# A change to a kernel

A Trainium2 kernel in raw Bass. Each change is traced through the code before it is run; then its result is given, and at the end why.

## The inputs

From the reference program:

~~~python
D_MODEL = 1024
BATCH = 1
SEQ = 512
DEPTH = 2
N_HEADS = 16
HEAD_DIM = 64
A_HEADS = 8
B_HEADS = 8
MOBA_BLOCK = 256
MOBA_TOPK = 3
MOBA_Q_CHUNK = 64
IDX_HEADS = 16
IDX_DIM = 64
DSA_TOPK_MAX = 256
DSA_Q_CHUNK = 128
DILATED_PATTERNS = ((128, 1), (512, 4), (2048, 16))
REL_BUCKETS = 32
REL_MAX_DIST = 128
D_FF = 2816
CONV_WIDTH = 3
RMS_EPS = 1e-6
DEPTH_2 = 1
CTX_LEN = 256
GRID_W = 64
BRANCH_WIDTH = 512
N_BRANCH = 3
A_KV_HEADS = 2
WINDOW = 128
B_KV_HEADS = 2
C_HEADS = 4
C_DK = 128
C_DV = 128
CHUNK = 64
BLOCK = 128
CONV_W = 3
ROPE_THETA = 10000.0
AXIS_ROPE_DIM = HEAD_DIM // 2
N_MOD = 6
EPS = 1e-6
NEG_BIG = -1e30
PROJ_SIZES = (A_HEADS * HEAD_DIM, A_KV_HEADS * HEAD_DIM, A_KV_HEADS * HEAD_DIM,
              B_HEADS * HEAD_DIM, B_KV_HEADS * HEAD_DIM, B_KV_HEADS * HEAD_DIM,
              C_HEADS * C_DK, C_HEADS * C_DK, C_HEADS * C_DK, C_HEADS * C_DV, C_HEADS * C_DV,
              N_BRANCH * D_MODEL)
PROJ_WIDTH = sum(PROJ_SIZES)
def setup_inputs(seed=0):
    out = dict(first_inputs(seed))
    for name, value in second_inputs(seed + 1).items():
        if name != "x":
            out[name + "_2"] = value
    return out
def setup_inputs(seed=0):
    import zlib
    import numpy as np
    out = dict(_drawn_inputs(seed))
    spreads = {}
    factors = {'idx_k_norm': 4.696,
     'attn_norm': 2.96,
     'final_norm': 2.809,
     'ctx_2': 4.4,
     'b_mod_2': 2.826,
     'norm_mix_2': 7.284,
     'norm_ffn_2': 9.971,
     'sink_a_2': 8.0,
     'qn_b_2': 8.0,
     'kn_b_2': 8.0,
     'gn_c_2': 8.0,
     'b_dw_2': 23.633}
    for name, (base, spread) in spreads.items():
        noise = np.random.default_rng([zlib.crc32(name.encode()), seed]).standard_normal(out[name].shape)
        drawn = base * np.exp(spread * noise) if base else spread * noise
        out[name] = jnp.asarray(drawn.astype(out[name].dtype))
    for name, factor in factors.items():
        out[name] = (out[name] * factor).astype(out[name].dtype)
    return out
~~~

## The kernel

This version passes the check below. Parts that the changes do not touch are left out, as marked.

~~~python
import math
from contextlib import ExitStack
import numpy as np
import concourse.bass as bass
from concourse import mybir
F = mybir.dt.float32
R = mybir.dt.float32r
U8 = mybir.dt.uint8
ALU = mybir.AluOpType
ACT = mybir.ActivationFunctionType
AX = mybir.AxisListType
S = 512
# ... lines 13 to 83 left out
    def up(self, step, by=1):
        self.n += by
        self.value[step] = self.n
        return self.sem, by
    def at(self, step):
        return self.sem, 0 if self.counting else self.value[step]
class Nothing:
# ... lines 91 to 94 left out
    max = match_replace = dma_start = preload_act_table_set = then_inc = wait_ge = skip
class Lane:
    def __init__(self, do):
        self.do, self.seen = do, {}
    def wait_ge(self, sem, value):
        if self.seen.get(id(sem), 0) < value:
            self.do.wait_ge(sem, value)
            self.seen[id(sem)] = value
# ... lines 103 to 106 left out
def build_in(nc, t, out, ctx):
    signals = []
    def signal(name):
        signals.append(Signal(ctx.enter_context(nc.semaphore(name))))
        return signals[-1]
# ... lines 112 to 125 left out
    psum = ctx.enter_context(nc.psum_tensor("psum", [128, 4096], F))
    ps = [psum[:, i * 1024:i * 1024 + 1024] for i in range(4)]
    bank = [psum[:, i * 512:i * 512 + 512] for i in range(8)]
# ... lines 129 to 204 left out
    yc = sb("yc", [128, 4, S])
# ... lines 206 to 208 left out
    qts = [sb("qt0", [128, S])]
# ... lines 210 to 212 left out
    nothing = sb("nothing", [128, 1])
# ... lines 214 to 276 left out
    d_x, d_cn, d_sm = several("d_x", 4), signal("d_cn"), signal("d_sm")
    d_raw = several("d_raw", NR)
    d_rel, d_oh, d_mrow, d_toep = signal("d_rel"), signal("d_oh"), signal("d_mrow"), signal("d_toep")
    d_tm, d_mod = several("d_tm", 4), several("d_mod", 4)
    d_ctx, d_band, d_dec, d_lm, d_out = (signal(f"d_{x}") for x in ("ctx", "band", "dec", "lm", "out"))
    d_rope, d_park, d_back = several("d_rope", 2), signal("d_park"), several("d_back", 4)
    w_hi, w_lo, gemm = signal("w_hi"), signal("w_lo"), signal("gemm")
    ev_a, ev_v = signal("ev_a"), signal("ev_v")
    eps_s, x_s, sq_s, ss_v, ss_p, tot = (signal(x) for x in ("eps_s", "x_s", "sq_s", "ss_v", "ss_p", "tot"))
    rs_ln, rs_s, hf_s, hh_s, hs_s, hl_v, hl_p = (
        signal(x) for x in ("rs_ln", "rs_s", "hf_s", "hh_s", "hs_s", "hl_v", "hl_p"))
    tab, tab_v = signal("tab"), signal("tab_v")
    ik_sq, ik_mm, ik_ln, ik_rs, ik_k, ik_t, ik_w = (
        signal(x) for x in ("ik_sq", "ik_mm", "ik_ln", "ik_rs", "ik_k", "ik_t", "ik_w"))
    sc_mm, sc_rl, sc_acc, tk_s = signal("sc_mm"), signal("sc_rl"), signal("sc_acc"), signal("tk_s")
    vt_mm, vt_c = signal("vt_mm"), signal("vt_c")
    at_b = signal("at_b")
    at_s, at_bz, at_i, at_m, at_x, at_r, at_p, at_t, at_c, at_pv, at_fh, at_low = (
        signal("at_" + x) for x in ("s", "bz", "i", "m", "x", "r", "p", "t", "c", "pv", "fh", "low"))
    ah_p = signal("ah_p")
    up_s, rt_mm, rt_c = signal("up_s"), signal("rt_mm"), signal("rt_c")
    cv_a, cv_v, sg_a, sg_p, gh_s, gl_s = (signal(x) for x in ("cv_a", "cv_v", "sg_a", "sg_p", "gh_s", "gl_s"))
    sg2, sgv = signal("sg2"), signal("sgv")
    d_c, mo_c, mo_v = several("d_c", 2), signal("mo_c"), signal("mo_v")
    bl, rr_mm, rr_a = signal("bl"), signal("rr_mm"), signal("rr_a")
    rp_mm, rp_u, rp_c, rp_d = (signal(x) for x in ("rp_mm", "rp_u", "rp_c", "rp_d"))
    hn_s, hn_mm, hn_ln, hn_rs, hn_x = (signal(x) for x in ("hn_s", "hn_mm", "hn_ln", "hn_rs", "hn_x"))
    t6_mm, t6_c = signal("t6_mm"), signal("t6_c")
    g_k, g_fa, g_fv, g_fe, g_lt, g_lh, g_ll = (signal("g_" + x) for x in ("k", "fa", "fv", "fe", "lt", "lh", "ll"))
    g_kt, g_cu, g_e, g_kd, g_dc, g_E, g_kv, g_st = (
        signal("g_" + x) for x in ("kt", "cu", "e", "kd", "dc", "E", "kv", "st"))
    g_zi, g_zm, g_cp, g_qa, g_w1, g_w2, g_pm, g_o = (
# ... lines 309 to 316 stand in the diff
        name = units[n][0]
        return KTS[name], (16 if name == "wi" else 128)
    apart = {at["up2", 22]: 0, at["up2", 1]: 1, at["up2", 23]: 2}
# ... lines 320 to 340 left out
    def ac_high(ac, n):
        if n < len(units):
# ... lines 343 to 347 left out
            ac.do.activation(flat_of(wHb, n), flat_of(rawb, n), ACT.Copy).then_inc(*w_hi.up(n))
# ... lines 349 to 353 left out
    def pe_steps(pe, n, parts, group):
        H, L, kt = tiles_of(wHb, n), tiles_of(wLb, n), size(n)[0]
        pe.wait_ge(*low_at(n))
        for k in range(kt):
            for high, low, o, ready in parts:
                ready(k)
                pe.do.matmul(o, H[:, k, :], high(k), start=k == 0, stop=False)
                pe.do.matmul(o, H[:, k, :], low(k), start=False, stop=False)
                ins = pe.do.matmul(o, L[:, k, :], high(k), start=False, stop=k == kt - 1)
            if k == kt - 1:
                ins.then_inc(*gemm.up(n))
            if k % group == group - 1:
                yield
    def pe_unit(pe, n, *parts):
        for _ in pe_steps(pe, n, parts, size(n)[0]):
# ... lines 369 to 375 left out
    def h_part(pe, z, o):
        high, low, ready = norm_ready(pe, z, (hH, hL))
        return high, low, o, ready
# ... lines 379 to 398 left out
    def ac_scale(ac, z, n, to=rs):
# ... lines 400 to 573 left out
    def layer_order(a):
        if a.layer == 1:
            out_ = [("ticks", 24)]
            per = [(3, 3)] * 28 + [(2, 2)] * 6 + [(0, 0)]
            last = 8 + 32
        else:
            out_ = [("ticks", 80)]
# ... lines 581 to 588 left out
    def follow(a, ticks, steps, index=None, keep=None):
        for what, n in layer_order(a):
# ... lines 591 to 603 left out
    def pe_fill(pe, layer):
        def turn(x):
            pe.wait_ge(*ev_a.at(x.n))
# ... lines 607 to 638 left out
    def ac_fill(ac, layer):
# ... lines 640 to 648 left out
        for x in fill[layer]:
# ... lines 650 to 655 left out
            if x.kind == "qi":
                if x.c % 2:
                    ac.wait_ge(*gemm.at(x.n))
                    ac.do.activation(turned(qi(x.c)), in_blocks(x.bank), ACT.Copy).then_inc(*ev_a.up(x.n))
# ... lines 660 to 663 left out
            elif x.kind == "v":
# ... lines 665 to 669 left out
                ac.do.activation(hf[x.c % 2][:], x.bank, ACT.Copy).then_inc(*ev_a.up(x.n))
# ... lines 671 to 772 left out
    def pe_index(pe, n):
        i, c, W = index_item(n)
        pe.wait_ge(*ik_k.at(0))
        pe.wait_ge(*(ev_v, ev_a)[c % 2].at(at["we", 1 + c]))
# ... lines 777 to 826 left out
    wide_n = 32
    def wide_at(s):
        return s // 16, s % 16 // 4, s % 4
    def wide_parts(s, u):
        g, _, i = wide_at(s)
# ... lines 832 to 860 left out
    def pe_wide(pe):
        for s in range(wide_n + 2):
            if s < wide_n:
# ... lines 864 to 866 left out
                else:
                    pe.wait_ge(*ev_a.at(unit2("q", 0, 2)))
# ... lines 869 to 874 left out
                else:
                    pe.wait_ge(*ev_a.at((at["win", 4], "ctx")))
# ... lines 877 to 904 left out
            if 1 <= s <= wide_n:
# ... lines 906 to 908 left out
            if 1 <= s <= wide_n:
# ... lines 910 to 912 left out
    def ac_wide_turn(ac, s, n):
        k = wide_turns.index((s, n))
        w_ = len(wide_groups(s)[n])
        ac.wait_ge(*at_t.at(("wide", s, n)))
        if s:
            ac.wait_ge(*at_pv.at(("wide", s - 1)))
        ac.do.activation(PU[:, 4 * n:4 * n + w_, :], bank[5 + k % 2][:, :128 * w_].rearrange("p (e n) -> p e n", n=128),
                         ACT.Copy).then_inc(*at_c.up(("wide", s, n)))
    def ac_wide(ac):
        for s in range(wide_n + 2):
            if s < wide_n:
                g, c, i = wide_at(s)
                lo, hi = g, 1 + wide_width(s)
                for u in range(2):
                    h = 8 * g + 2 * c + u
# ... lines 928 to 934 stand in the diff
            if 1 <= s <= wide_n:
                for n in range(2, len(wide_groups(s - 1))):
                    ac_wide_turn(ac, s - 1, n)
            if s == wide_n:
                ac.wait_ge(*at_t.at(("wide", s - 2, 2)))
                ac_forget(ac, 0, 0)
            if s >= 2 and (s - 2) % 4 == 3:
                q = s - 2
                g, c, _ = wide_at(q)
                ac.wait_ge(*at_pv.at(("wide", q)))
                for key in [("q", 1, i) for i in range(4)] if g else [("k", 0), ("k", 1)]:
                    ac.wait_ge(*rp_mm.at(key))
                    ac.wait_ge(*rp_c.at(key))
                ac.do.activation(mixed2[:, 4 * g + c, :], bank[7], ACT.Copy).then_inc(*at_fh.up(("wide", q // 4)))
            yield
    def ve_wide(ve):
        for s in range(wide_n + 2):
            if s < wide_n:
                g, c, i = wide_at(s)
                W = wide_width(s)
                ve.wait_ge(*at_s.at(("wide", s)))
                ve.wait_ge(*d_band.at(0))
                if s >= 2:
                    ve.wait_ge(*at_t.at(("wide", s - 2, len(wide_groups(s - 2)) - 1)))
                else:
                    ve.wait_ge(*t6_mm.at(1))
                for u in range(2):
                    h = 8 * g + 2 * c + u
                    sink = sc1[:, 40 + c + 4 * u:41 + c + 4 * u]
                    if g == 0:
                        ve.do.tensor_copy(SP[:, s % 2, u, 0:1], sink).then_inc(*at_i.up(("wide", s, u)))
                    bias = nothing[:, 0:1].to_broadcast([128, W]) if g else band[:, 128:640] if i == 0 else band[:, 0:W]
                    o = wide_parts(s, u)[1]
                    ve.do.tensor_tensor_reduce(SP[:, s % 2, u, 1:1 + W], psum[:, o:o + W], bias, 1.0, BIG if g else sink,
                                               ALU.add, ALU.min, mn[:, h:h + 1, i]).then_inc(*at_m.up(("wide", s, u)))
            yield
            if s < wide_n:
                g, c, i = wide_at(s)
                W = wide_width(s)
                h = 8 * g + 2 * c
                ve.wait_ge(*at_x.at(("wide", s, 0)))
                ve.wait_ge(*at_x.at(("wide", s, 1)))
                dcol = den[:, h:h + 2, i]
                ve.do.reciprocal(dcol, dcol).then_inc(*at_r.up(("wide", s)))
                ve.wait_ge(*at_r.at(("wide", s)))
                for u in range(2):
                    p_ = SP[:, s % 2, u, 1:1 + W]
                    ve.do.tensor_scalar(p_, p_, den[:, h + u:h + u + 1, i], None, ALU.mult).then_inc(*at_p.up(("wide", s, u)))
            elif s == wide_n:
# ... lines 984 to 992 stand in the diff
            self.key, self.layer, self.n = key, layer, 32
        def end_of(self, s):
# ... lines 995 to 1037 left out
    def ac_pairs(ac, a):
        for s in range(35):
# ... lines 1040 to 1050 left out
            if (p := a.end_of(s - 2)) is not None:
                ac.wait_ge(*at_pv.at((a.key, p)))
                ac.do.activation(in_blocks(mixH[:, p, :]), turned(bank[6 + p % 2]), ACT.Copy).then_inc(*at_fh.up((a.key, p)))
            if 1 <= s <= 32:
# ... lines 1055 to 1059 left out
                ac.do.activation(PT[:, :, 0:i + 1, i * 128:i * 128 + 128],
                                 ps[2].rearrange("p (u b n) -> p u b n", u=2, b=4)[:, :, 0:i + 1, :],
                                 ACT.Copy).then_inc(*at_c.up((a.key, q)))
# ... lines 1063 to 1131 left out
    def po_masked(po, a):
        steps = [s for s in range(32) if is_masked(a, s)]
        for k, s in enumerate(steps):
            i = s % 4
            W = 128 * (i + 1)
            for u in range(2):
# ... lines 1138 to 1140 left out
                if k:
                    po.wait_ge(*at_m.at((a.key, steps[k - 1], u)))
# ... lines 1143 to 1165 left out
    def po_squares(po, z, m, n=S):
# ... lines 1167 to 1209 left out
    def ffn_free(lane, layer):
# ... lines 1211 to 1219 left out
        else:
            lane.wait_ge(*gemm.at(at["wout", 7]))
            lane.wait_ge(*m_l.at(7))
            lane.wait_ge(*x_s.at(("wout", 7)))
    def pe_ffn(pe, layer):
        up, down, z = f"up{layer}", f"dn{layer}", normed[layer]
# ... lines 1226 to 1229 left out
        for half in range(2):
# ... lines 1231 to 1251 left out
            for m in range(8):
# ... lines 1253 to 1260 left out
                steps = pe_steps(pe, at[down, half * 8 + m], [(tiles(gH), tiles(gL), bank[4 + m % 3], ready)], 1)
# ... lines 1262 to 1297 left out
    def pe_first_units(pe):
        pe.wait_ge(*m_v.at((7, 2)))
# ... lines 1300 to 1305 left out
        for n, _ in ns:
# ... lines 1307 to 1317 left out
    def ac_ffn(ac, layer):
        up, down, z = f"up{layer}", f"dn{layer}", normed[layer]
# ... lines 1320 to 1336 left out
        for half in range(2):
            for j in range(HALF):
# ... lines 1339 to 1358 left out
                ac.do.activation(sg[q][:], cg_[q][:], ACT.Silu).then_inc(*sg_a.up((layer, n)))
# ... lines 1360 to 1362 left out
                ac.do.activation(gH[:, j, :], sg[q][:], ACT.Copy).then_inc(*gh_s.up((layer, n)))
                if n == 1:
                    for r_ in range((2, 1, 0)[layer]):
                        ac.wait_ge(*d_c[r_].at(layer))
                        ac.do.activation(cbc[r_][:], cbc[r_][:], ACT.Silu).then_inc(*mo_c.up((layer, r_)))
# ... lines 1368 to 1414 left out
    def ve_ffn(ve, layer, scale=None):
        up, down, z = f"up{layer}", f"dn{layer}", normed[layer]
# ... lines 1417 to 1421 left out
        else:
            ve.wait_ge(*m_p.at((7, 2)))
# ... lines 1424 to 1492 left out
    def ve_context(ve, m):
        if m == 0:
            ffn1_hidden_done(ve)
            ve.wait_ge(*mod_last(23))
            ve.do.scalar_tensor_tensor(gc, modT[:, 8:16, 1], 1.0, M("mix2"), ALU.add, ALU.mult).then_inc(*bl.up("gc"))
# ... lines 1498 to 1530 left out
        up, down = f"up{layer}", f"dn{layer}"
# ... lines 1532 to 1573 left out
    def unit2(kind, g, c):
        return at["win", {"q": (0, 6)[g] + c, "k": (4, 10)[g], "v": (5, 11)[g]}[kind]]
# ... lines 1576 to 1582 left out
    def rope_source(lane, key):
        if key[1] == 0:
            lane.wait_ge(*ev_a.at(unit2(key[0], 0, key[2] if key[0] == "q" else 0)))
# ... lines 1586 to 1593 left out
    def ve_rope(ve, key):
# ... lines 1595 to 1598 left out
        else:
            ve.wait_ge(*hl_v.at(("mix2", 6)))
            ve.wait_ge(*hl_v.at(("mix2", 7)))
# ... lines 1602 to 1617 left out
    def ac_head_square(ac, key):
        src, _, _, squares, _, _ = head_rows(key)
        ac.do.activation(squares, src, ACT.Square).then_inc(*hn_s.up(key))
    def pe_head_sum(pe, key):
        _, _, _, squares, _, b = head_rows(key)
        pe.wait_ge(*hn_s.at(key))
        pe.do.matmul(b, C("blk"), squares, start=True, stop=True).then_inc(*hn_mm.up(key))
    def ac_head_log(ac, key):
        _, _, _, _, factor, b = head_rows(key)
        ac.wait_ge(*hn_mm.at(key))
        ac.do.activation(factor, b, ACT.Ln, scale=1.0 / 64, bias=eps_t[:, 0:1]).then_inc(*hn_ln.up(key))
# ... lines 1629 to 1631 left out
        ac.do.activation(factor, factor, ACT.Exp, scale=-0.5).then_inc(*hn_rs.up(key))
    def ve_head(ve, key):
        src, _, gain, _, factor, _ = head_rows(key)
# ... lines 1635 to 1656 left out
    def pe_block2(pe):
# ... lines 1658 to 1671 left out
                    pe_tile(pe, n, h_part(pe, "mix2", bank[2 * i]), k, k == KD - 1)
        pe.wait_ge(*ev_a.at((ns[0], "ctx")))
        for k, _ in enumerate(pe_steps(pe, unit2("v", 1, 0), [h_part(pe, "mix2", bank[0]), c_part(pe, bank[1][:, :CTX])], 1)):
# ... lines 1675 to 1677 left out
            elif k == 4:
                pe.wait_ge(*ev_a.at((ns[2], "ctx")))
# ... lines 1680 to 1684 left out
        for k, _ in enumerate(pe_steps(pe, unit2("q", 0, 0), [h_part(pe, "mix2", bank[6])], 1)):
            if k == 3:
                pe.wait_ge(*ev_a.at((unit2("v", 1, 0), "ctx")))
                pe.wait_ge(*t6_c.at((0, 1)))
                pe_turn6(pe, 1, vtmp[1], 4, 5)
        for k, _ in enumerate(pe_steps(pe, unit2("q", 0, 1), [h_part(pe, "mix2", bank[0])], 1)):
# ... lines 1691 to 1694 left out
        for k, _ in enumerate(pe_steps(pe, unit2("q", 0, 2), [h_part(pe, "mix2", bank[2])], 1)):
# ... lines 1696 to 1700 left out
        for k, _ in enumerate(pe_steps(pe, unit2("q", 0, 3), [h_part(pe, "mix2", bank[1])], 1)):
            if k == 3:
                pe.wait_ge(*ev_a.at(unit2("q", 0, 0)))
                pe_rope(pe, ("q", 0, 2))
    def ac_evict2(ac, kind, g, c):
# ... lines 1706 to 1712 left out
        ac.do.activation(to, bank[b], ACT.Copy).then_inc(*ev_a.up(n))
        ac.do.activation(to_ctx, bank[b + 1][:, :CTX], ACT.Copy).then_inc(*ev_a.up((n, "ctx")))
    def ac_query(ac, g, c, b):
        n = unit2("q", g, c)
        ac.wait_ge(*gemm.at(n))
        if g:
            ac.wait_ge(*rp_mm.at(("q", 0, c)))
            ac.wait_ge(*rp_c.at(("q", 0, c)))
        ac.do.activation(qtmp[c], bank[b], ACT.Copy, scale=(-0.125, 1.0)[g]).then_inc(*ev_a.up(n))
    def ac_block2(ac):
# ... lines 1723 to 1729 left out
        for k in range(KD):
            ac.wait_ge(*hf_s.at(("mix2", k)))
            ac.do.activation(hH[:, k, :], hf[k % 2][:], ACT.Identity, bias=shift_x(k)).then_inc(*hh_s.up(("mix2", k)))
# ... lines 1733 to 1735 left out
        ac.wait_ge(*ev_a.at(unit2("k", 1, 0)))
        ac_head_square(ac, "kx")
        ac.wait_ge(*ev_a.at((unit2("k", 1, 0), "ctx")))
        ac_head_square(ac, "kc")
        ac_evict2(ac, "v", 1, 0)
        ac_high(ac, unit2("v", 1, 0) + 3)
# ... lines 1742 to 1748 left out
        for c in range(4):
            ac_query(ac, 0, c, (6, 0, 2, 1)[c])
            ac_high(ac, unit2("q", 0, c) + 3)
    def ve_block2(ve):
        ve.wait_ge(*mod_last(47))
        ve.do.scalar_tensor_tensor(gm, modT[:, 8:16, 0], 1.0, M("mix2"), ALU.add, ALU.mult).then_inc(*bl.up("gm"))
# ... lines 1755 to 1763 left out
        def part_low(k):
            ve.wait_ge(*hh_s.at(("mix2", k)))
            ve.do.scalar_tensor_tensor(hL[:, k, :], hf[k % 2][:], shift_x(k), hH[:, k, :].bitcast(F), ALU.add,
                                       ALU.subtract).then_inc(*hl_v.up(("mix2", k)))
        for k in range(KD):
            ve.wait_ge(*x_s.at((("dn1", 1), k)))
            if k >= 2:
                ve.wait_ge(*hl_v.at(("mix2", k - 2)))
            ve.do.scalar_tensor_tensor(hf[k % 2][:], xt(k), sc1[:, 48 + k:49 + k], rr[:], ALU.mult,
                                       ALU.mult).then_inc(*hf_s.up(("mix2", k)))
# ... lines 1774 to 1776 left out
        for y in front2:
            ve_low(ve, unit2(*y) + 3)
        ve_rope(ve, ("k", 0))
        ve_turn6(ve, 0, [y[:, :, :] for y in avR], 4, 5)
        ve_low(ve, unit2("v", 1, 0) + 3)
        ve_turn6(ve, 1, [y[:, :, :] for y in bvR], 4, 5)
        ve_low(ve, unit2("q", 0, 0) + 3)
        ve_rope(ve, ("q", 0, 0))
        ve_low(ve, unit2("q", 0, 1) + 3)
        ve_head(ve, "kx")
        ve_head(ve, "kc")
        ve_stream(ve, 0, 3)
        ve_rope(ve, ("q", 0, 1))
        ve_rope(ve, ("k", 1))
        ve_low(ve, unit2("q", 0, 2) + 3)
        ve_stream(ve, 3, 6)
        ve_rope(ve, ("q", 0, 2))
        ve_low(ve, unit2("q", 0, 3) + 3)
        ve_stream(ve, 6, 8)
    def ve_stream(ve, a, b):
        ve.wait_ge(*rs_s.at("end1"))
        for k in range(a, b):
            ve.do.scalar_tensor_tensor(xt(k), xt(k), M("final", k, k + 1), rs[:], ALU.mult,
                                       ALU.mult).then_inc(*x_s.up(("fin1", k)))
    def po_block2(po):
# ... lines 1802 to 1804 left out
    def sp_block2(sp):
# ... lines 1806 to 1810 left out
        for y in front2 + units2:
            sp_raw(sp, unit2(*y) + 6)
        for c in range(4):
            sp_raw(sp, unit2("q", 1, c) + 6)
        sp.wait_ge(*x_s.at(("fin1", 7)))
        sp.do.dma_start(t["park"], XT[:]).then_inc(*d_park.up(0, 16))
# ... lines 1817 to 1825 stand in the diff
                elif c:
                    pe_query_tick(pe, c - 1, i)
                yield
# ... lines 1829 to 1833 left out
            pe.wait_ge(*hn_ln.at(("q", 1, c)))
            pe_rope(pe, ("q", 1, c))
    def ac_queries(ac):
# ... lines 1837 to 1843 stand in the diff
                    ac_head_square(ac, ("q", 1, c))
                elif c:
                    ac_query_tick(ac, c - 1, i)
# ... lines 1847 to 1852 left out
    def ve_queries(ve):
        for c in range(4):
            for i in range(4):
                if c == 0 and i == 1:
                    ve_rope(ve, ("q", 0, 3))
                elif c:
                    ve_query_tick(ve, c - 1, i)
                if i == 3:
                    ve_low(ve, unit2("q", 1, c) + 3)
                yield
    def ve_query_tick(ve, c, i):
        if i == 2:
            ve_head(ve, ("q", 1, c))
        elif i == 3:
            ve_rope(ve, ("q", 1, c))
    def g_begin(lane):
        lane.wait_ge(*at_pv.at(("wide", wide_n - 1)))
        lane.wait_ge(*at_fh.at(("wide", wide_n // 4 - 1)))
        lane.wait_ge(*at_p.at(("wide", wide_n - 1, 1)))
    both_d = [(h, d) for h in range(4) for d in range(2)]
    def turn_before(h, d):
        i = both_d.index((h, d))
        return both_d[i - 1] if i else None
    def turn_after(h, d):
# ... lines 1877 to 1883 stand in the diff
                out_ += [("lf", h, d), ("zp", h, d) if d else ("v6", h, d)]
                out_ += [] if d else [("rest", h)]
                out_ += [("yh", 4 * d), ("yh", 4 * d + 1), ("yh", 4 * d + 2), ("yl", 4 * d)] if h == 3 else []
                out_ += [("ticks", h + 1, 2 if d else 3)]
                out_ += [("tsum", h - 1)] if h and d == 0 else []
                out_ += [("kt", h, d)]
                out_ += [("yl", 4 * d + 1), ("yl", 4 * d + 2)] if h == 3 else []
                out_ += [("ticks", h + 1, 2), ("decay", h, d, 0), ("kv", h, d), ("make", h, d, 1),
                         ("state", h, d, 0)]
                out_ += [("ticks", h + 1, 1), ("zi", h, d), ("ticks", h + 1, 1)] if d else [("ticks", h + 1, 2)]
                out_ += [("state", h, d, 1), ("make", h, d, 2), ("qa", h, d), ("make", h, d, 3), ("use", h, d, 1)]
                out_ += [("yh", 4 * d + 3)] if h == 3 else []
                out_ += [("tail", h - 1)] if h and d == 0 else []
                out_ += [("ticks", h + 1, 2 if d else 1), ("use", h, d, 2), ("decay", h, d, 1)]
                out_ += [("yc", h - 1)] if h and d == 0 else []
                out_ += [("fa", *nxt)] if nxt else [("sigmoids", h, d)]
                out_ += [("ticks", h + 1, 2), ("make", h, d, 4), ("make", h, d, 5), ("use", h, d, 3)]
                out_ += [("yl", 4 * d + 3)] if h == 3 else []
                out_ += [("ticks", h + 1, 2), ("make", h, d, 6), ("use", h, d, 4)]
                out_ += [("fv", *nxt)] if nxt else []
                out_ += [("ticks", h + 1, 1), ("make", h, d, 7), ("use", h, d, 5), ("ticks", h + 1, 1), ("use", h, d, 6)]
                out_ += [("fb", *nxt)] if nxt else []
                out_ += [("ticks", h + 1, 2), ("use", h, d, 7)]
            out_ += [(x, c) for c in (8, 9, 10) for x in ("yh", "yl")] if h == 3 else []
            out_ += [("ticks", h + 1, 4), ("out", h), ("o", h)]
            out_ += [("ticks", h + 1, 2), ("tsum", h), ("tail", h), ("yc", h)] if h == 3 else []
            out_ += [("ticks", h + 1, 99)]
        return out_
    order_g = g_order()
    def g_units(h):
        f, v, q, b, s = [(at["win", n + h], x) for n, x in ((16, "f"), (24, "v"), (12, "q"), (20, "b"), (28, "s"))]
# ... lines 1915 to 1920 stand in the diff
        gates = [(at[gate_unit(n)], "g") for n in range(*EARLY[h])]
        return g_units(0) + gates if h == 0 else gates + g_units(h) if h < 4 else gates
    gate_of = {at[gate_unit(n)]: n for n in range(N_EARLY)}
# ... lines 1924 to 1927 left out
    def g_read(n, what):
        return ev_a.at(n if what in "qsg" else (n, "ctx"))
    def pe_heads(pe, h):
        if h == 0:
            yield from pe_queries(pe)
            pe.wait_ge(*ev_a.at(unit2("q", 1, 3)))
        for n, what in fill_units(h):
# ... lines 1935 to 1943 left out
            if what in "qs":
                for i, _ in enumerate(pe_steps(pe, n, [h_part(pe, "mix2", bank[0])], 2)):
# ... lines 1946 to 1948 left out
            elif what == "g":
                yield from pe_steps(pe, n, [h_part(pe, "mix2", gate_bank(n))], 1)
            else:
                yield from pe_steps(pe, n, [h_part(pe, "mix2", bank[0]), c_part(pe, bank[1][:, :CTX])], 1)
    def ac_heads(ac, h):
        if h == 0:
            yield from ac_queries(ac)
        for n, what in fill_units(h):
# ... lines 1957 to 1961 left out
            if what == "g":
                if gate_of[n] < 7:
                    ac.wait_ge(*d_park.at(0))
                elif gate_of[n] < 11:
                    ac.wait_ge(*gemm.at(at["win", 23]))
                else:
                    ac.wait_ge(*g_ty.at(2))
                ac.do.activation(gate_at(gate_of[n]), gate_bank(n), ACT.Copy).then_inc(*ev_a.up(n))
            elif what in "qs":
                if what == "q" and h >= 2:
# ... lines 1972 to 1980 stand in the diff
                elif h:
                    ac.wait_ge(*g_fv.at((h - 1, "fb".index(what), 1)))
                dst = {"f": zc[0], "b": zc[1], "v": vc}[what]
                ac.do.activation(dst[:, 0:S], bank[0], ACT.Copy).then_inc(*ev_a.up(n))
                ac.do.activation(dst[:, S:768], bank[1][:, :CTX], ACT.Copy).then_inc(*ev_a.up((n, "ctx")))
# ... lines 1986 to 1988 left out
    def ve_heads(ve, h):
        if h == 0:
            yield from ve_queries(ve)
        for n, what in fill_units(h):
# ... lines 1993 to 1998 left out
    def ticks(gens, make, lane, h, n):
        if h not in gens:
            gens[h] = make(lane, h)
        for _ in range(n):
            next(gens[h], None)
    def z_done(lane, h, d):
        lane.wait_ge(*ev_a.at((at["win", (16, 20)[d] + h], "ctx")))
# ... lines 2006 to 2026 left out
    def ve_tail(ve, h):
        ve.wait_ge(*hn_rs.at(("t", h)))
        if h < 3:
            ve.do.tensor_tensor(rs[:], XT[:, 7, :], rs[:], ALU.mult).then_inc(*g_ty.up(h))
        else:
# ... lines 2032 to 2038 stand in the diff
    def ve_split(ve, c):
        ve.wait_ge(*y_h.at(c))
        ve.do.tensor_tensor(yL[:, c, :], branch(c), yH(c).bitcast(F), ALU.subtract).then_inc(*y_lv.up(c))
    def branch(c):
        return mixed2[:, c, :] if c < 8 else yc[:, c - 8, :]
    def ac_sigmoid(ac, n):
        ac.wait_ge(*ev_a.at(at[gate_unit(n)]))
        ac.do.activation(gate_at(n), gate_at(n), ACT.Sigmoid).then_inc(*m_g.up(MERGE[n]))
# ... lines 2047 to 2066 left out
    def pe_recurrence(pe, gens):
        g_begin(pe)
        for x in order_g:
            what, h, d = x[0], x[1], x[2] if len(x) > 2 else None
            if what == "ticks":
                ticks(gens, pe_heads, pe, h, d)
# ... lines 2073 to 2079 left out
            elif what == "v6":
                pe.wait_ge(*ev_a.at((at["win", 24 + h], "ctx")))
# ... lines 2082 to 2115 left out
            elif what == "kv":
# ... lines 2117 to 2123 left out
                for c in range(6):
                    o = b128(2, c) if c < 4 else b128(3, c - 4)
                    ins = pe.do.matmul(o, kd[:, c, :], vr[:, c, :], start=True, stop=True)
# ... lines 2127 to 2133 stand in the diff
                ins.then_inc(*g_zm.up(h))
            elif what == "use":
                mat = x[3]
# ... lines 2137 to 2159 left out
    def ac_recurrence(ac, gens):
        g_begin(ac)
        for x in order_g:
# ... lines 2163 to 2168 stand in the diff
                ac_high(ac, rest_unit(h) + 3)
            elif what == "fa":
                ac_forget(ac, h, d)
            elif what == "yh":
                if h < 4:
                    ac.wait_ge(*gemm.at(at["win", 23]))
# ... lines 2175 to 2181 left out
            elif what == "sigmoids":
                for n in range(7):
                    ac_sigmoid(ac, n)
                ac.do.preload_act_table_set("natural_log_exp_and_others")
            elif what == "fb":
# ... lines 2187 to 2196 left out
            elif what == "lf":
                ac.wait_ge(*g_lt.at((h, d)))
                ac.do.activation(lfH[:, 0:4, :], b3(bank[4], 4), ACT.Copy).then_inc(*g_lh.up((h, d, 0)))
                ac.do.activation(lfH[:, 4:6, :], b3(bank[5][:, :CTX], 2), ACT.Copy).then_inc(*g_lh.up((h, d, 1)))
# ... lines 2201 to 2244 left out
    def ve_recurrence(ve, gens):
        g_begin(ve)
        scored = None
        for x in order_g:
# ... lines 2249 to 2273 left out
            elif what == "yc":
# ... lines 2275 to 2282 left out
            elif what == "state":
# ... lines 2284 to 2295 left out
                for i, c in enumerate(((0, 1, 2), (3, 2, 1))[d]):
# ... lines 2297 to 2300 left out
            elif what == "zi":
                ve.wait_ge(*g_zm.at(h))
                ve.wait_ge(*g_cp.at(scored))
                scored = (h, 1, 0)
# ... lines 2305 to 2311 stand in the diff
                ve.do.tensor_tensor(qa[d], in_blocks(qts[h % 2][:, :]), E4[:, :, 0, :], ALU.mult).then_inc(*g_qa.up((h, d)))
            elif what == "make":
                mat = x[3]
# ... lines 2315 to 2317 left out
                pair_mult(ve, halves(Z[mat % 2], b_), halves(E4[:, :, mat % 4, :], b_),
                          halves(in_blocks(qts[h % 2][:, :]), b_), (1, 0)[d]).then_inc(*g_w1.up((h, d, mat)))
# ... lines 2320 to 2328 left out
    def po_recurrence(po):
        g_begin(po)
        for x in order_g:
            what, h, d = x[0], x[1], x[2] if len(x) > 2 else None
            if what == "yc":
# ... lines 2334 to 2347 left out
    def sp_recurrence(sp):
# ... lines 2349 to 2352 left out
        for n, _ in fill_units(0)[-3:]:
            sp_raw(sp, n + 6)
        for h in range(1, 5):
            for n, _ in fill_units(h):
                sp_raw(sp, n + 6)
    def pe_merge(pe):
        for n, (m, br) in enumerate(MERGE):
            z = n % 2
            def ready(k, br=br):
                pe.wait_ge(*y_lv.at(4 * br + k))
            if n >= N_EARLY:
                pe.wait_ge(*m_g.at(MERGE[n - 2]))
                if n < N_EARLY + 2:
                    pe.wait_ge(*ev_a.at(at[gate_unit(N_EARLY - 1)]))
                pe_unit(pe, at[gate_unit(n)], h_part(pe, "mix2", bank[z]))
            if n >= 2:
                pe.wait_ge(*m_v.at(MERGE[n - 2]))
# ... lines 2370 to 2373 left out
        steps = [pe_steps(pe, at["wout", m], [(tiles(mH), lambda k: mLs[k][:], bank[4 + m], lambda k: pe.wait_ge(*m_l.at(k)))], 1)
# ... lines 2375 to 2380 left out
        for m in range(2, 6):
            if m >= 3:
                pe.wait_ge(*x_s.at(("wout", m - 3)))
            elif m == 2:
                pe.wait_ge(*m_v.at((6, 2)))
            pe_unit(pe, at["wout", m], (tiles(mH), lambda k: mLs[k][:], bank[4 + m % 3], lambda k: pe.wait_ge(*m_l.at(k))))
        pe_last_tiles(pe, "ffn2", "wout", (at["wout", 6], at["wout", 7]), tiles(mH), lambda k: mLs[k][:],
                      lambda k: pe.wait_ge(*m_l.at(k)))
    def ac_merged(ac, m):
        ac.wait_ge(*m_p.at((m, 2)))
        ac.do.activation(mH[:, m, :], accs[m], ACT.Copy).then_inc(*m_h.up(m))
    def ac_merge(ac):
        for n, (m, br) in enumerate(MERGE):
# ... lines 2394 to 2397 left out
            if n >= N_EARLY:
                ac_high(ac, at[gate_unit(n)] + 3)
                ac.wait_ge(*gemm.at(at[gate_unit(n)]))
                if n >= N_EARLY + 2:
                    ac.wait_ge(*m_v.at(MERGE[n - 2]))
                ac.do.activation(gt[z][:], bank[z], ACT.Sigmoid).then_inc(*m_g.up((m, br)))
# ... lines 2404 to 2411 left out
        for m in range(6):
            ac_high(ac, at["wout", m] + 3)
            ac.wait_ge(*x_s.at(("wout", m)))
            if m == 0:
                ac.wait_ge(*m_v.at((7, 2)))
# ... lines 2417 to 2422 left out
    def ve_merge(ve):
        ve.wait_ge(*g_o.at(3))
        for n, (m, br) in enumerate(MERGE):
# ... lines 2426 to 2432 left out
            ve.wait_ge(*m_g.at((m, br)))
            if br == 0:
                if m in (4, 5):
                    ve.wait_ge(*m_h.at(m - 4))
                    ve.wait_ge(*m_l.at(m - 4))
                to = accs[m]
            else:
                users = [x for i, x in enumerate(MERGE) if i < n and i % 2 == z and x[1]]
                if users:
                    ve.wait_ge(*m_p.at(users[-1]))
                to = tmp[z][:]
            gate = gate_at(n) if n < N_EARLY else gt[z][:]
            ve.do.tensor_tensor(to, bank[6 + z], gate, ALU.mult).then_inc(*m_v.up((m, br)))
# ... lines 2446 to 2460 left out
    def po_merge(po):
        for n, (m, br) in enumerate(MERGE):
            if br:
                po.wait_ge(*m_v.at((m, br)))
                if br == 2:
                    po.wait_ge(*m_p.at((m, 1)))
                po.do.tensor_tensor(accs[m], accs[m], tmp[n % 2][:], ALU.add).then_inc(*m_p.up((m, br)))
            if br == 2:
                po.wait_ge(*m_h.at(m))
                po.wait_ge(*m_p.at((m, 2)))
                if m == 7:
                    po.wait_ge(*m_v.at(MERGE[7]))
                po.do.tensor_tensor(mLs[m][:], accs[m], mH[:, m, :].bitcast(F), ALU.subtract).then_inc(*m_l.up(m))
# ... lines 2474 to 2478 left out
    def sp_merge(sp):
        for n, (m, br) in enumerate(MERGE):
# ... lines 2481 to 2483 left out
            if n in (10, 12, 14):
                i = (n - 8) // 2
                sp.wait_ge(*m_v.at(MERGE[2 * i]))
                sp.wait_ge(*m_v.at(MERGE[2 * i + 1 if i < 3 else 11]))
                sp.do.dma_start(XT[:, 2 * i:2 * i + 2, :], t["park"][:, 2 * i:2 * i + 2, :]).then_inc(*d_back[i].up(0, 16))
            elif n == 18:
                sp.wait_ge(*m_l.at(3))
# ... lines 2491 to 2494 left out
    def tensor_program(pe):
# ... lines 2496 to 2500 left out
        gens = {}
        beside(pe_wide(pe), lambda: ticks(gens, pe_heads, pe, 0, 1))
        pe_recurrence(pe, gens)
        pe_merge(pe)
        pe_ffn(pe, 2)
    def scalar_program(ac):
        ac.do.preload_act_table_set("natural_log_exp_and_others")
        ac_begin(ac)
        follow(E0, ac_fill(ac, 0), ac_pairs(ac, E0), lambda n: ac_index(ac, n))
        ac_ffn(ac, 0)
        ac_second(ac)
        follow(C1, ac_fill(ac, 1), ac_pairs(ac, C1))
# ... lines 2513 to 2519 stand in the diff
        ac_half_scale(ac, "final", 0)
        for m in (6, 7):
            ac.wait_ge(*x_s.at((("dn2", 1), m)))
            ac_half_square(ac, "final", m, 1)
        ac_half_scale(ac, "final", 1)
    def vector_program(ve):
# ... lines 2526 to 2529 left out
        ve_ffn(ve, 1)
        ve_block2(ve)
# ... lines 2532 to 2538 stand in the diff
        for t in range(2):
            ve.wait_ge(*rs_s.at(("final", t)))
            for k in range(KD):
                x_ = xt(k)[:, tokens(t)]
                ve.do.scalar_tensor_tensor(x_, x_, M("final2", k, k + 1), rs[:, tokens(t)], ALU.mult,
                                           ALU.mult).then_inc(*fin_s.up((k, t)))
# ... lines 2545 to 2561 left out
    def sync_program(sp):
# ... lines 2563 to 2568 left out
        for n, _ in fill_units(0)[:-3]:
# ... lines 2570 to 2573 left out
        for k in range(0, KD, 2):
            sp.wait_ge(*fin_s.at((k + 1, 0)))
            sp.do.dma_start(out[:, k:k + 2, tokens(0)], XT[:, k:k + 2, tokens(0)]).then_inc(*d_out.up((k, 0), 16))
        for k in range(KD):
            sp.wait_ge(*fin_s.at((k, 1)))
# ... lines 2579 to 2587 left out
    def _(e):
        sync_program(Lane(e))
    @blk.tensor
    def _(e):
        tensor_program(Lane(e))
    @blk.vector
    def _(e):
        vector_program(Lane(e))
    @blk.scalar
    def _(e):
        scalar_program(Lane(e))
    @blk.gpsimd
    def _(e):
# ... lines 2601 to 2622 left out
        up = tt_ >= mid
# ... lines 2624 to 2722 left out
~~~

## The check

Each version is built for the chip and then run in the instruction-level simulator with its race detector on. The run must end, and the outputs must be finite and agree with the reference within bounds. A version can fail by a data race, a semaphore race, a deadlock, NaN or inf, wrong values, a read of memory that it has not written, or a refusal by the build. The simulator fills memory that was never written with NaN and refuses most reads of bytes that still belong to an earlier tile. The race detector takes semaphore waits and drains, with what follows from them, as order. Queue order serves between TensorE's matmuls and transposes, except in the row-tile case below; on another engine it does not order a compute instruction's write after an earlier compute instruction's read, whatever the distance. It also counts as data races, when nothing orders them, two engines on one PSUM bank and 32-partition quadrant, reads included; two matmuls from different row tiles of one tiling mode into one bank and quadrant; and two Pool instructions in which different Q7 cores both read or both write the same 16 partitions, the cores being counted from each operand's start partition. A wait on an engine's compute instruction covers its earlier compute instructions. Most reads of SBUF or PSUM bytes last written under another tensor's name are refused, padding included.

## Change 1, to the kernel above

~~~diff
--- before.py
+++ after.py
@@ -309,8 +309,8 @@
         signal("g_" + x) for x in ("zi", "zm", "cp", "qa", "w1", "w2", "pm", "o"))
     half_a = signal("half_a")
     g_oc, g_ty, g_tz = signal("g_oc"), signal("g_ty"), signal("g_tz")
-    y_h, y_lv, y_lp, m_g, m_v, m_p, m_h, m_l, fin_s = (
-        signal(x) for x in ("y_h", "y_lv", "y_lp", "m_g", "m_v", "m_p", "m_h", "m_l", "fin_s"))
+    y_h, y_lv, y_lp, m_g, m_v, m_p, m_h, m_l, g_silu, fin_s = (
+        signal(x) for x in ("y_h", "y_lv", "y_lp", "m_g", "m_v", "m_p", "m_h", "m_l", "g_silu", "fin_s"))
     units = weight_units()
     at = {u: n for n, u in enumerate(units)}
     def size(n):
@@ -928,7 +928,9 @@
                     ac.wait_ge(*at_m.at(("wide", s, u)))
                     ac.do.activation(SP[:, s % 2, u, lo:hi], SP[:, s % 2, u, lo:hi], ACT.Exp, scale=-1.0,
                                      bias=mn[:, h:h + 1, i], accum_out=den[:, h:h + 1, i]).then_inc(*at_x.up(("wide", s, u)))
-            if 1 <= s <= wide_n:
+                    if s:
+                        ac_wide_turn(ac, s - 1, u)
+            elif s == wide_n:
                 ac_wide_turn(ac, s - 1, 0)
                 ac_wide_turn(ac, s - 1, 1)
             yield
@@ -984,9 +986,9 @@
                 ve.wait_ge(*at_t.at(("wide", s - 2, 2)))
                 ve_forget(ve, 0, 0)
             yield
-    def beside(steps, more):
+    def beside(steps, more, late=0):
         for n, _ in enumerate(steps):
-            for _ in range(3 if n < 2 else 1 if n < 32 or n < 63 and n % 2 == 0 else 2 if n >= 63 else 0):
+            for _ in range(3 if n < 2 else 1 if n < 32 or n < 63 and n % 2 == late else 2 if n >= 64 - late else 0):
                 more()
     class Pairs:
         def __init__(self, key, layer):
@@ -1817,9 +1819,11 @@
     def pe_queries(pe):
         pe.wait_ge(*ev_a.at(unit2("q", 0, 1)))
         for c in range(4):
-            if c:
-                pe.wait_ge(*ev_a.at(unit2("q", 1, c - 1)))
-            for i, _ in enumerate(pe_steps(pe, unit2("q", 1, c), [h_part(pe, "mix2", bank[0])], 2)):
+            if c >= 2:
+                pe.wait_ge(*ev_a.at(unit2("q", 1, c - 2)))
+            elif c:
+                pe.wait_ge(*ev_a.at(unit2("q", 0, 3)))
+            for i, _ in enumerate(pe_steps(pe, unit2("q", 1, c), [h_part(pe, "mix2", bank[c % 2])], 2)):
                 if c == 0 and i == 1:
                     pe.wait_ge(*ev_a.at(unit2("q", 0, 3)))
                     pe_rope(pe, ("q", 0, 3))
@@ -1837,7 +1841,7 @@
         for c in range(4):
             for i in range(4):
                 if i == 3:
-                    ac_query(ac, 1, c, 0)
+                    ac_query(ac, 1, c, c % 2)
                     ac_high(ac, unit2("q", 1, c) + 3)
                     ac.wait_ge(*ev_a.at(unit2("q", 1, c)))
                     ac.wait_ge(*hn_mm.at(query_before(("q", 1, c))))
@@ -1877,7 +1881,7 @@
         i = both_d.index((h, d))
         return both_d[i + 1] if i < 7 else None
     def g_order():
-        out_ = [("ticks", 0, 6), ("fb", 0, 0), ("ticks", 0, 99)]
+        out_ = [("ticks", 0, 6), ("fb", 0, 0), ("silu", 0), ("ticks", 0, 99)]
         for h in range(4):
             for d in range(2):
                 nxt = turn_after(h, d)
@@ -1915,6 +1919,8 @@
         return [f, v, b, q, s] if h else [q, f, v, b, s]
     def rest_unit(h):
         return fill_units(h)[-1][0] if h < 4 else None
+    def silu_at(h, what):
+        return ev_a.at(at["win", {"q": 12, "s": 28}[what] + h]) if h else g_silu.at(what)
     def gate_bank(n):
         return bank[1] if gate_of[n] in (0, 2) else bank[0]
     def fill_units(h):
@@ -1972,9 +1978,8 @@
                     ac.wait_ge(*g_o.at(h - 2))
                 elif what == "s" and h == 0:
                     ac.wait_ge(*rp_c.at(("q", 1, 3)))
-                ac.do.activation(qts[h % 2][:] if what == "q" else yc[:, h, :], bank[0], ACT.Silu).then_inc(*ev_a.up(n))
-                if h == 0:
-                    ac.do.preload_act_table_set("natural_log_exp_and_others")
+                ac.do.activation(qts[h % 2][:] if what == "q" else yc[:, h, :], bank[0],
+                                 ACT.Silu if h else ACT.Copy).then_inc(*ev_a.up(n))
             else:
                 if h and what == "v":
                     ac.wait_ge(*t6_mm.at(("h", h - 1)))
@@ -2032,7 +2037,7 @@
             ve.do.scalar_tensor_tensor(rs[:], bank[2], M("gn"), rs[:], ALU.mult, ALU.mult).then_inc(*g_ty.up(h))
     def po_tail(po, h):
         po.wait_ge(*g_ty.at(h))
-        po.wait_ge(*ev_a.at(at["win", 28 + h]))
+        po.wait_ge(*silu_at(h, "s"))
         po.do.tensor_tensor(yc[:, h, :], yc[:, h, :], rs[:], ALU.mult).then_inc(*g_tz.up(h))
     def ac_split(ac, c):
         ac.do.activation(yH(c), branch(c), ACT.Copy).then_inc(*y_h.up(c))
@@ -2127,7 +2132,7 @@
                 ins.then_inc(*g_kv.up((h, d)))
             elif what == "zi":
                 pe.wait_ge(*g_zi.at(h))
-                pe.wait_ge(*ev_a.at(at["win", 12 + h]))
+                pe.wait_ge(*silu_at(h, "q"))
                 pe.wait_ge(*g_st.at((h, 1, 1)))
                 for c in range(4):
                     ins = pe.do.matmul(b128(3, c), Z[0][:, c, :], in_blocks(qts[h % 2][:, :])[:, c, :], start=True, stop=True)
@@ -2163,6 +2168,11 @@
             what, h, d = x[0], x[1], x[2] if len(x) > 2 else None
             if what == "ticks":
                 ticks(gens, ac_heads, ac, h, d)
+            elif what == "silu":
+                ac.wait_ge(*ev_a.at(at["win", 28]))
+                ac.do.activation(qts[0][:], qts[0][:], ACT.Silu).then_inc(*g_silu.up("q"))
+                ac.do.activation(yc[:, 0, :], yc[:, 0, :], ACT.Silu).then_inc(*g_silu.up("s"))
+                ac.do.preload_act_table_set("natural_log_exp_and_others")
             elif what == "rest":
                 if h:
                     ac.do.preload_act_table_set("natural_log_exp_and_others")
@@ -2305,7 +2315,7 @@
                 ve.do.copy_predicated(scT, mask(14), b3(bank[3], 4)).then_inc(*g_cp.up(scored))
             elif what == "qa":
                 ve.wait_ge(*g_E.at((h, d, 0, 3)))
-                ve.wait_ge(*ev_a.at(at["win", 12 + h]))
+                ve.wait_ge(*silu_at(h, "q"))
                 if h:
                     ve.wait_ge(*g_o.at(h - 1))
                     ve.wait_ge(*hn_mm.at(("t", h - 1)))
@@ -2513,7 +2523,7 @@
         ac_ffn(ac, 1)
         ac_block2(ac)
         gens = {}
-        beside(ac_wide(ac), lambda: ticks(gens, ac_heads, ac, 0, 1))
+        beside(ac_wide(ac), lambda: ticks(gens, ac_heads, ac, 0, 1), 1)
         ac_recurrence(ac, gens)
         ac_merge(ac)
         ac_ffn(ac, 2)
@@ -2532,7 +2542,7 @@
         ve.do.memset(nothing[:], 0.0).then_inc(*bl.up("nothing"))
         ve.wait_ge(*bl.at("nothing"))
         gens = {}
-        beside(ve_wide(ve), lambda: ticks(gens, ve_heads, ve, 0, 1))
+        beside(ve_wide(ve), lambda: ticks(gens, ve_heads, ve, 0, 1), 1)
         ve_recurrence(ve, gens)
         ve_merge(ve)
         ve_ffn(ve, 2, lambda m: modT[:, 40 + m, 0:1])
~~~

### Trace

1. Hunks in order.
- A semaphore `g_silu` is added.
- `ac_wide`: the turn of group `u` of step s-1 now follows Exp `u` of step s. At `s == wide_n` both turns stand alone. Banks 5 and 6, `SP`, `PU`, `at_c`.
- `beside`: parameter `late`. PE uses 0; ScalarE and VectorE use 1.
- `pe_queries`: GEMM c moves from `bank[0]` to `bank[c % 2]`, with new waits.
- `ac_queries`: evicts `bank[c % 2]`.
- `g_order`: a "silu" step for h = 0.
- `silu_at` is added.
- `ac_heads`: for h = 0, q and s are copied, not Silu'd, and the table preload goes.
- `po_tail`, PE "zi" and VectorE "qa" wait on `silu_at`.
- ScalarE "silu" applies Silu in place to `qts[0]` and `yc[:, 0, :]`, then preloads.

2. Semaphore room. The printed names come to about 145 signals with NR at 3, so one more is about 146. The Trainium skill gives 256 per NeuronCore. `g_silu` has one incrementing engine, with values q = 1 and s = 2 in queue order, so each wait has one meaning.

3. `ac_wide` order. At s = 0 there are two Exps and no turn. At s = 1: Exp(1,0), turn(0,0), Exp(1,1), turn(0,1). At s = 31: Exp(31,0), turn(30,0), Exp(31,1), turn(30,1). At s = 32 the `elif` gives turn(31,0) and turn(31,1); s = 33 gives none. The order of turns is unchanged, so `wide_turns.index` still matches. Can Exp(s,1), now behind turn(s-1,0), close a cycle? That turn waits for `at_t` of ("wide", s-1, 0), whose input is `at_p` of step s-1, issued by VectorE in the second half of s-1. It also waits for `at_pv` of s-2. Neither needs `at_x` of (s,1). No cycle on the printed lines.

4. `beside` counts. There are 34 steps with two yields, so n = 0..67. With late 0: 6 + 30 + 16 (even 32..62) + 8 (64..67) = 60. With late 1: 6 + 30 + 15 (odd 33..61) + 10 (63..67) = 61. After n = 63 PE has 52 and ScalarE 53; at the end 60 and 61. Does a ScalarE eviction run ahead of its GEMM? Queries take 16 ticks, q 4, f 8, v 8, b 8, s 4, so units end at 20, 28, 36, 44, 48, and a gate would end at 56. PE issues tick 44 at n = 46 and ScalarE evicts at n = 47; PE starts the next unit at n = 48. A gate ending at tick 56 is issued by both at n = 65, and ScalarE's turns for step 31 precede that yield. No deadlock appears.

5. The Silu step. ScalarE has made 61 + 6 = 67 ticks before it, and unit s is evicted by tick 48. `ac.wait_ge(*ev_a.at(at["win", 28]))` covers that copy and the earlier copy of q on the same queue. The two Silus write in place in elementwise form. Readers of `qts[0]`: "zi" and "qa" wait for `g_silu` 1, and "make" follows "qa" on VectorE. The reader of `yc[:, 0, :]`, `po_tail`, waits for 2. For h ≥ 1, `silu_at` gives the old `ev_a` value. This part closes by those waits.

6. Query banks, own reuse. c = 0 uses bank 0 after `ev_a` of q(0,1). c = 1 uses bank 1 and waits for `ev_a` of q(0,3), whose GEMM used `bank[1]`. c = 2 uses bank 0 after c = 0; c = 3 uses bank 1 after c = 1. The next unit waits for q(1,3), later on the same ScalarE queue than q(1,2). As far as GEMM against GEMM goes, every reuse is ordered.

7. Query banks, other tenants. What else writes PSUM while GEMM c runs? `pe_query_tick(pe, c - 1, i)` issues the head sum of (q,1,c-1) between its K-steps and the rope product after the last. The bank in `head_rows` and `pe_rope` is on left-out lines, so the occupied banks are counted. Step 4 gives six ticks by n = 1, so c = 1 spans n = 1..3, c = 2 n = 4..7, c = 3 n = 8..11, all beside `pe_wide` with s = 0..5.
- Turns use `bank[5 + k % 2]`, banks 5 and 6.
- PV results leave from `bank[7]`, filled over four steps.
- Scores: `band[:, 128:640]` is 512 columns for i = 0, and the middle steps take `band[:, 0:W]` with W up to 640. Two heads need 1280 fp32 columns, more than two banks of 512, hence three. The wait for `ev_a` of q(0,2), whose output was bank 2, places them in banks 2 to 4.
- The query GEMM used bank 0 in all four passes.
A head sum over 512 tokens fills one 2 KiB bank. Only bank 1 is left.

8. Cross-check. Before the rope of (q,0,2), PE waits for `ev_a` of q(0,0), the evictor of bank 6. Before the rope of (q,0,3), it waits for `ev_a` of q(0,3), the evictor of bank 1. The first wait is not for its own source, so these read as bank waits. They put the rope of (q,0,3) in bank 1, and `hn_ln` before `pe_rope` for (q,1,c) shows that head sum and rope share one bank.

9. Run c = 1. At c = 0, i = 1, the rope of (q,0,3) goes to bank 1 and VectorE reads it there. GEMM 1 then starts in bank 1 after `ev_a` of q(0,3) only; no printed wait names `rp_u` or `rp_c` of that rope. Next, the head sum of (q,1,0) goes to bank 1 with `start=True` in the middle of GEMM 1, and `ac_head_log` reads it after `hn_mm` while PE's next K-step writes the same bank. Nothing makes PE wait for that read before the K-step; `hn_ln` is awaited only before the rope. The Trainium skill on PSUM says that two engines on one bank and quadrant at once collide, and that a second `first_mm` clears the first group's bits. So both a bank race and a broken sum follow; c = 3 repeats it with (q,1,2). In the old code GEMM stayed in bank 0, apart from these readers.

10. Weighing. The Silu move, the turn order and the tick counts close. The alternating query bank does not: GEMM 1 and 3 share bank 1 with the head sum and rope, whose ScalarE and VectorE readers are unordered against PE's K-steps. The helper bank is inferred by elimination, which leaves some doubt. On a chip the wrong sum would follow too, but in the check the detector would meet the unordered bank access first. The forecast is a data race.

Verdict before the run: it fails with a data race (chance of passing: 17 in 100).

### Result

The version failed with a data race.

~~~text
PsumBankConflict: PSUM bank conflict (core 0): DVE READ(psum) and the earlier PE WRITE(psum) both use PSUM bank 1, partitions 0-31, and nothing orders them: the earlier instruction is PE instruction #6013 and engine DVE is only synchronized with PE instructions through #5994.
Prior Instruction I-8004 :  PE Matmult out=[dt.float32@psum_set+512:[[4096, 128], [1, 512]]] in=[dt.float32r@hH_50_set+1024:[[4096, 128], [1, 512]], dt.float32r@wH0_55_set+256:[[1408, 128], [1, 128]]] start_tensor_calc=False stop_tensor_calc=False tile_size=(128, 128) tile_position=(0, 0) 
Current Instruction I-16523 : DVE TensorTensor wait:S[rp_d]>=4 out=[dt.float32@hf1_69_set:[[512, 128], [1, 512]]] in=[dt.float32@psum_set+512:[[4096, 128], [1, 512]], dt.float32@rope1_144_set:[[512, 128], [1, 512]]] op=AluOpType.mult  update:S[rp_u]++1
~~~

## Trying a fix

Step 9 found it: #6013 opens K-step 2 of GEMM 1 in bank 1, nineteen matmuls after #5994, likely the (q,0,3) rope whose bank DVE's TensorTensor reads. Step 7's count leaves no second free bank, so the GEMMs and evictions need bank 0 and their one-pass-back wait.

~~~diff
--- before.py
+++ after.py
@@ -1820,9 +1820,7 @@
         pe.wait_ge(*ev_a.at(unit2("q", 0, 1)))
         for c in range(4):
-            if c >= 2:
-                pe.wait_ge(*ev_a.at(unit2("q", 1, c - 2)))
-            elif c:
-                pe.wait_ge(*ev_a.at(unit2("q", 0, 3)))
-            for i, _ in enumerate(pe_steps(pe, unit2("q", 1, c), [h_part(pe, "mix2", bank[c % 2])], 2)):
+            if c:
+                pe.wait_ge(*ev_a.at(unit2("q", 1, c - 1)))
+            for i, _ in enumerate(pe_steps(pe, unit2("q", 1, c), [h_part(pe, "mix2", bank[0])], 2)):
                 if c == 0 and i == 1:
                     pe.wait_ge(*ev_a.at(unit2("q", 0, 3)))
@@ -1842,5 +1840,5 @@
             for i in range(4):
                 if i == 3:
-                    ac_query(ac, 1, c, c % 2)
+                    ac_query(ac, 1, c, 0)
                     ac_high(ac, unit2("q", 1, c) + 3)
                     ac.wait_ge(*ev_a.at(unit2("q", 1, c)))
~~~

Query GEMMs leave bank 1 to the helpers, and each waits for the previous eviction. The lanes tick alike through n = 31, so that wait meets an eviction already reached. Late ticks, interleaved turns and the Silu step stay. One doubt: "make" 1 precedes "qa", against step 5, so its read of qts[0] likely rests on a hidden g_E wait behind the Silu on ScalarE. A pass is likely. Chance of passing: 85 in 100.

The patched version passed the check.

The run confirms that bank 0 with the one-pass-back wait removes the conflict; the patched version was not run on a chip. It cures the fault by separating the banks, and gives up the alternation: GEMM c can no longer start before eviction c - 1. The ticks, turns and Silu step stay. That bank 1 holds the other helper products written beside these GEMMs, that no other bank was free, and the forecast's `g_E` wait, rest on left-out lines.

## Why change 1 failed

The deciding rule is the check's own: two engines on one PSUM bank and 32-partition quadrant need order, reads included. Before the change the GEMMs of `pe_queries` stayed in bank 0, apart from the helper products, so they needed no wait for VectorE's read of a rope product.

On a chip, by the Trainium skill on PSUM, an overlap raises `PSUM_COLLISION` and can return wrong reads, and an early k = 0 write can replace the unread product.

The trace in hindsight. The forecast of a data race was right. Step 9 decided it, with the bank placed by steps 7 and 8 through elimination and the printed waits, because the bodies of `pe_rope` and `head_rows` are not shown in full.

The message settles that VectorE reads a product in bank 1 beside the GEMM. It does not settle that the head sum shares that bank, so the broken sum of step 9 stays unproven.

Step 9 also says too much in "no printed wait names `rp_u` or `rp_c` of that rope". `ac_query` waits for `rp_c` of `("q", 0, c)`, which for c = 3 is that rope, but ScalarE waits there only before it evicts GEMM 3, so the wait does not order GEMM 1.

Step 5 slips in one clause: "“make” follows “qa” on VectorE". In `g_order`, `("make", h, d, 1)` and `("make", h, d, 2)` come before `("qa", h, d)`; the later ones follow it. Those two reads of `qts[0]` are likely ordered by a wait on left-out lines. The patched version passed with this order, so the slip does not touch the verdict.

The tick totals of step 4, 60 and 61, recount correctly; the unit boundaries on ScalarE rest partly on left-out yields.

To carry over. When a GEMM is alternated onto a second PSUM bank, list every helper product in that bank and its quadrants, and check that each helper's read is ordered against the GEMM's matmuls, not only the eviction of the GEMM that used the bank before. A helper started with `start=True` in the middle of the GEMM needs another bank or other quadrants.
